# A change to a kernel

A Trainium2 kernel in Tile for eight cores. Each change is traced through the code before it is run; then its result is given, and at the end why.

## The inputs

From the reference program:

~~~python
D_MODEL = 2048
BATCH = 1
SEQ = 512
DEPTH = 2
N_MIXERS = 2
N_FOX = (DEPTH + 1) // 2
N_RWKV = DEPTH // 2
FOX_HEAD_DIM = 64
FOX_HEADS = D_MODEL // FOX_HEAD_DIM
Q_BLOCK = 128
RWKV_HEAD_DIM = 64
RWKV_HEADS = D_MODEL // RWKV_HEAD_DIM
DECAY_LORA = max(32, int(round(1.8 * math.sqrt(D_MODEL) / 32)) * 32)
ICLR_LORA = max(32, int(round(1.8 * math.sqrt(D_MODEL) / 32)) * 32)
VRES_LORA = max(32, int(round(1.3 * math.sqrt(D_MODEL) / 32)) * 32)
N_SHIFT_MIX = 6
NORM_EPS = 1e-6
LNX_EPS = 64e-5
kernel_name = "fox_rwkv7_interleaved_adaln_trunk"
_drawn_inputs = setup_float32
def setup_float32(seed: int = 0) -> dict:
    key = jax.random.key(0)
    ks = iter(jax.random.split(key, 40))
    D, H = D_MODEL, FOX_HEADS
    def nrm(shape, scale):
        return jax.random.normal(next(ks), shape, jnp.float32) * scale
    def uni(shape, lo, hi):
        return jax.random.uniform(next(ks), shape, jnp.float32, minval=lo, maxval=hi)
    return {
        "x": nrm((BATCH, SEQ, D), 1.0),
        "c": nrm((BATCH, D), 1.0),
        "norm_w": 1.0 + nrm((DEPTH, D), 0.02),
        "w_mod": nrm((DEPTH, D, 3 * D), D ** -0.5),
        "b_mod": nrm((DEPTH, 3 * D), 0.02),
        "fox_w_in": nrm((N_FOX, D, 4 * D + H), D ** -0.5),
        "fox_b_f": uni((N_FOX, H), 1.0, 4.0),
        "fox_q_norm_w": 1.0 + nrm((N_FOX, FOX_HEAD_DIM), 0.02),
        "fox_k_norm_w": 1.0 + nrm((N_FOX, FOX_HEAD_DIM), 0.02),
        "fox_w_out": nrm((N_FOX, D, D), D ** -0.5),
        "rwkv_mu": uni((N_RWKV, N_SHIFT_MIX, D), 0.0, 1.0),
        "rwkv_w_in": nrm((N_RWKV, 4, D, D), D ** -0.5),
        "rwkv_w0": uni((N_RWKV, D), -6.0, -1.0),
        "rwkv_w1": nrm((N_RWKV, D, DECAY_LORA), D ** -0.5),
        "rwkv_w2": nrm((N_RWKV, DECAY_LORA, D), 0.5 * DECAY_LORA ** -0.5),
        "rwkv_a0": nrm((N_RWKV, D), 0.1),
        "rwkv_a1": nrm((N_RWKV, D, ICLR_LORA), D ** -0.5),
        "rwkv_a2": nrm((N_RWKV, ICLR_LORA, D), 0.5 * ICLR_LORA ** -0.5),
        "rwkv_v0": nrm((N_RWKV, D), 0.1),
        "rwkv_v1": nrm((N_RWKV, D, VRES_LORA), D ** -0.5),
        "rwkv_v2": nrm((N_RWKV, VRES_LORA, D), 0.5 * VRES_LORA ** -0.5),
        "rwkv_k_k": 0.85 + nrm((N_RWKV, D), 0.02),
        "rwkv_k_a": 1.0 + nrm((N_RWKV, D), 0.02),
        "rwkv_r_k": nrm((N_RWKV, RWKV_HEADS, RWKV_HEAD_DIM), 0.1),
        "rwkv_lnx_w": 1.0 + nrm((N_RWKV, D), 0.02),
        "rwkv_lnx_b": nrm((N_RWKV, D), 0.02),
        "rwkv_w_out": nrm((N_RWKV, D, D), D ** -0.5),
    }
def setup_float32(seed=0):
    import zlib
    import numpy as np
    out = dict(_drawn_inputs(seed))
    spreads = {}
    factors = {'norm_w': 3.114,
     'fox_q_norm_w': 8.0,
     'fox_k_norm_w': 8.0,
     'rwkv_a0': 3.169,
     'rwkv_v0': 2.924,
     'rwkv_lnx_w': 40.631,
     'rwkv_lnx_b': 39.123,
     'rwkv_k_k': 4.902,
     'rwkv_k_a': 2.676}
    for name, (base, spread) in spreads.items():
        noise = np.random.default_rng([zlib.crc32(name.encode()), seed]).standard_normal(out[name].shape)
        drawn = base * np.exp(spread * noise) if base else spread * noise
        out[name] = __import__('jax').numpy.asarray(drawn.astype(out[name].dtype))
    for name, factor in factors.items():
        out[name] = (out[name] * factor).astype(out[name].dtype)
    return out
def setup_inputs():
    return {k: jnp.asarray(v).astype(jnp.bfloat16) for k, v in setup_float32(0).items()}
~~~

## The kernel

This version passes the check below.

~~~python
import math
import numpy as np
import ml_dtypes
from concourse import mybir
import concourse.bass as bass
BF = mybir.dt.bfloat16
F32 = mybir.dt.float32
F16 = mybir.dt.float16
ALU = mybir.AluOpType
ACT = mybir.ActivationFunctionType
AX = mybir.AxisListType
RG = [list(range(8))]
C8 = ("core_a", "core_b", "hbm")
LNEXP = "natural_log_exp_and_others"
def input_shard_spec():
    s1 = (None, C8)
    return {
        "rwkv_mu": (None, None, C8),
        "rwkv_w_in": (None, None, None, C8),
        "rwkv_w1": (None, C8, None),
        "rwkv_a1": (None, C8, None),
        "rwkv_v1": (None, C8, None),
        "rwkv_w2": (None, None, C8),
        "rwkv_a2": (None, None, C8),
        "rwkv_v2": (None, None, C8),
        "rwkv_w0": s1, "rwkv_a0": s1, "rwkv_v0": s1,
        "rwkv_k_k": s1, "rwkv_k_a": s1, "rwkv_r_k": (None, C8, None),
        "rwkv_lnx_w": s1, "rwkv_lnx_b": s1,
        "rwkv_w_out": (None, None, C8),
        "fox_w_out": (None, None, C8),
        "fox_b_f": s1,
    }
def _const_table():
    p = np.arange(128)[:, None]
    j = np.arange(128)[None, :]
    q = p % 64
    j64 = np.arange(64)[None, :]
    cols, off = [], {}
    n = 0
    def add(name, a):
        nonlocal n
        a = np.broadcast_to(np.asarray(a, np.float32), (128, a.shape[1]))
        off[name] = (n, n + a.shape[1])
        cols.append(a)
        n += a.shape[1]
    add("id", (p == j) * 1.0)
    add("blk", (p // 64 == j // 64) * 1.0)
    add("cen", (p == j) * 1.0 - (p // 64 == j // 64) / 64.0)
    add("caus", np.where(j > p, -1e30, 0.0))
    add("idc", (q == j64) * 1.0)
    add("ls", (q > j64) * 1.0)
    add("us", (q < j64) * 1.0)
    add("ui", (q <= j64) * 1.0)
    for b in (1, 2, 4, 8, 16, 32):
        add("lv%d" % b, (((q // b) % 2 == 1) & (q // b - 1 == j64 // b)) * 1.0)
    add("lvt1", ((j64 % 2 == 1) & (q == j64 - 1)) * 1.0)
    for h in range(4):
        add("sel%d" % h, ((p % 32 == h) & (p < 96)) * np.ones((1, 128)))
    return np.concatenate(cols, axis=1).astype(ml_dtypes.bfloat16), off
def kernel(tc, ins, outs):
    nc = tc.nc
    V, A, G, T = nc.vector, nc.scalar, nc.gpsimd, nc.tensor
    tab_np, off = _const_table()
    NT = tab_np.shape[1]
    tab = nc.inline_tensor(tab_np, name="const_tab")
    out = outs[0][0]
    def exchange(dst, src, pattern, kind):
        with tc.collective(replica_groups=RG, shared_outs=[dst], sems=1) as cc:
            (r,) = cc.sems
            inc = cc.remote_dma_broadcast_einops(dst, src, remote_sem=r, **{kind: pattern})
            cc.wait_inc(r, inc, acquire=[dst])
    from contextlib import ExitStack
    with tc.sbuf_pool(name="k", bufs=1) as kp, tc.sbuf_pool(name="w", bufs=1) as wp, \
            tc.sbuf_pool(name="fox", bufs=2) as fx, tc.psum_pool(name="ps", bufs=1) as pp:
        es = ExitStack()
        ea = es.enter_context(tc.sbuf_pool(name="early", bufs=2, reuse_waits="tile"))
        def big(shape, dt=BF):
            return fx.tile(shape, dt, name="bigt", tag="A", bufs=6)
        def ps(X, shape=(128, 512), dt=F32, tag="w"):
            return pp.tile(list(shape), dt, name="pst", tag=tag + X, bufs={"w": 3, "y": 1}[tag])
        pid = nc.sync.partition_id()
        ld = nc.sync.dma_start
        ch = lambda a: a.rearrange("(k p) -> k p", p=128)
        rc = kp.tile([16, 128], BF, name="rc")
        ld(out=rc[:], in_=ch(ins["c"][0]))
        ctab = kp.tile([128, NT], BF, name="ctab")
        cb = lambda n: ctab[:, off[n][0]:off[n][1]]
        ld(out=ctab[:, 0:128], in_=tab[:, 0:128])
        rb = kp.tile([20, 128], BF, name="rb")
        nc.scalar.preload_act_table_set(LNEXP)
        wmv = [ins["w_mod"][l].rearrange("(k p) n -> p k n", p=128) for l in range(2)]
        wm0 = [big([128, 8, 512]) for _ in range(2)]
        for half in range(2):
            for j in range(2):
                ld(out=wm0[half][:, :, j * 256:(j + 1) * 256],
                   in_=wmv[0][:, half * 8:half * 8 + 8, bass.ds(pid * 256 + j * 2048, 256)])
        for half in range(2):
            ld(out=rb[16 + half * 2:18 + half * 2, :], in_=ch(ins["b_mod"][0][bass.ds(pid * 256 + half * 2048, 256)]))
        ld(out=rb[0:16, :], in_=ch(ins["norm_w"][0]))
        xs = [big([128, 2, 2048]) for _ in range(2)]
        xsrc = lambda t: ins["x"][0][t * 128:(t + 1) * 128, :]
        for t in range(2):
            ld(out=xs[0][:, t, :], in_=xsrc(t))
        rr = kp.tile([38, 128], BF, name="rr")
        rq = kp.tile([2, 128], BF, name="rq")
        idb = cb("id")
        idf = kp.tile([128, 128], F32, name="idf")
        V.tensor_copy(out=idf[:], in_=idb)
        idh = kp.tile([128, 128], F16, name="idh")
        V.tensor_scalar(out=idh[:], in0=idb, scalar1=1.0, scalar2=None, op0=ALU.mult)
        ones = kp.tile([128, 128], BF, name="ones")
        G.memset(ones[:], 1.0)
        zeroc = kp.tile([128, 1], F32, name="zeroc")
        G.memset(zeroc[:], 0.0)
        eps_t = kp.tile([128, 1], F32, name="eps_t")
        V.memset(eps_t[:], 1e-6)
        lxe = kp.tile([128, 1], F32, name="lxe")
        V.memset(lxe[:], 64e-5)
        lnb = kp.tile([128, 1], F32, name="lnb")
        V.memset(lnb[:], 0.5 * math.log(2.0 ** 20))
        col = kp.tile([128, 76], F32, name="col")
        def cols(src, n, a):
            p = ps("B", (128, n), BF)
            T.transpose(p[:], src[:], idb[0:n, 0:n])
            V.tensor_copy(out=col[:, a:a + n], in_=p[:])
        cols(rc, 16, 0)
        th = kp.tile([128, 16], F32, name="thc")
        cact = kp.tile([128, 16], F16, name="cact")
        V.tensor_scalar(out=th[:], in0=col[:, 0:16], scalar1=-80.0, scalar2=None, op0=ALU.max)
        A.activation(out=th[:], in_=th[:], func=ACT.Exp, scale=-1.0)
        V.tensor_scalar(out=th[:], in0=th[:], scalar1=1.0, scalar2=None, op0=ALU.add)
        V.reciprocal(out=th[:], in_=th[:])
        V.tensor_tensor(out=cact[:], in0=th[:], in1=col[:, 0:16], op=ALU.mult)
        cols(rb, 20, 16)
        pm = ps("A", (128, 4))
        for b in range(4):
            for k in range(16):
                T.matmul(pm[:, b:b + 1], lhsT=wm0[k // 8][:, k % 8, b * 128:(b + 1) * 128], rhs=cact[:, k:k + 1], start=(k == 0), stop=(k == 15))
        mod0 = kp.tile([128, 4], F32, name="mod0")
        V.tensor_tensor(out=mod0[:], in0=pm[:], in1=col[:, 32:36], op=ALU.add)
        mall = kp.tile([128, 8, 4], F32, name="mall")
        exchange(mall[:], mod0[:], "R p f -> S p R f", "repeat")
        g0 = kp.tile([128, 8, 2], F32, name="g0")
        V.tensor_copy(out=xs[1][0:1, 0, 0:1], in_=mod0[0:1, 0:1])
        V.tensor_copy(out=xs[1][0:1, 1, 0:1], in_=mod0[0:1, 0:1])
        for t in range(2):
            ld(out=xs[1][:, t, :], in_=xsrc(2 + t))
        fwv = ins["fox_w_in"][0].rearrange("(k p) n -> p k n", p=128)
        fw = []
        for j in range(2):
            fw.append(big([128, 16, 256]))
            if j == 0:
                V.tensor_copy(out=fw[0][0:1, 0, 0:1], in_=mod0[0:1, 0:1])
                V.tensor_copy(out=fw[0][0:1, 8, 0:1], in_=mod0[0:1, 0:1])
            if j == 1:
                ld(out=ctab[:, 128:NT], in_=tab[:, 128:NT])
                for i, n in enumerate(("fox_q_norm_w", "fox_k_norm_w")):
                    for r in range(2):
                        ld(out=rq[i:i + 1, r * 64:r * 64 + 64], in_=ins[n][0:1, :])
                ld(out=rr[10:22, :], in_=ins["rwkv_mu"][0].rearrange("i (k p) -> (i k) p", p=128))
            for half in range(2):
                ld(out=fw[j][:, half * 8:half * 8 + 8, :], in_=fwv[:, half * 8:half * 8 + 8, bass.ds(pid * 256 + j * 2048, 256)])
        wf = ea.tile([128, 16, 4], BF, name="wf", bufs=1)
        ld(out=wf[:], in_=fwv[:, :, bass.ds(pid * 4 + 8192, 4)])
        bft = kp.tile([1, 4], BF, name="bft")
        ld(out=bft[:], in_=ins["fox_b_f"][0:1, :])
        for j in range(2, 4):
            fw.append(big([128, 16, 256]))
            ld(out=fw[j][:], in_=fwv[:, :, bass.ds(pid * 256 + j * 2048, 256)])
        def rstd(dst, src, n, nm):
            t1 = kp.tile([128, n], F32, name=nm + "a")
            A.activation(out=t1[:], in_=src, func=ACT.Ln, scale=1.0 / 2048, bias=eps_t[:])
            A.activation(out=dst, in_=t1[:], func=ACT.Exp, scale=-0.5)
        hT = ea.tile([128, 16, 512], F16, name="hT", bufs=1)
        junk = ea.tile([128, 1024], BF, name="junk", bufs=1)
        junk2 = ea.tile([128, 1024], BF, name="junk2", bufs=1)
        def stats(hf):
            ssq = kp.tile([128, 2, 2], F32, name="ssq%d" % hf)
            for t in range(2):
                A.activation(out=junk[:], in_=xs[hf][:, t, 0:1024], func=ACT.Square, accum_out=ssq[:, t, 0:1])
                V.scalar_tensor_tensor(out=junk2[:], in0=xs[hf][:, t, 1024:2048], scalar=1.0, in1=xs[hf][:, t, 1024:2048], op0=ALU.mult, op1=ALU.mult, accum_out=ssq[:, t, 1:2])
            sst = kp.tile([128, 2], F32, name="sst%d" % hf)
            V.tensor_tensor(out=sst[:], in0=ssq[:, :, 0], in1=ssq[:, :, 1], op=ALU.add)
            rx = kp.tile([128, 2], F32, name="rx%d" % hf)
            rstd(rx[:], sst[:], 2, "rx%d" % hf)
            return rx
        rxs = [stats(0)]
        V.scalar_tensor_tensor(out=g0[:], in0=mall[:, :, 2:4], scalar=1.0, in1=col[:, 16:32].rearrange("p (r b) -> p r b", b=2), op0=ALU.add, op1=ALU.mult)
        tc.no_sync_barrier()
        rxs.append(stats(1))
        for hf in range(2):
            dg = ea.tile([128, 2, 128], F16, name="dg")
            rx = rxs[hf]
            for t in range(2):
                V.tensor_scalar(out=dg[:, t, :], in0=idb, scalar1=rx[:, t:t + 1], scalar2=None, op0=ALU.mult)
            for k2 in range(8):
                pt = ps("AB"[k2 % 2], (128, 2, 256))
                for kk in range(2):
                    k = k2 * 2 + kk
                    for t in range(2):
                        T.matmul(pt[:, kk, t * 128:(t + 1) * 128], lhsT=xs[hf][:, t, k * 128:(k + 1) * 128], rhs=dg[:, t, :], start=True, stop=True, skip_group_check=True)
                for kk in range(2):
                    k = k2 * 2 + kk
                    o = hT[:, k, hf * 256:(hf + 1) * 256]
                    if k2 % 2 == 0:
                        A.activation(out=o, in_=pt[:, kk, :], func=ACT.Identity, scale=g0[:, k // 2, k % 2:k % 2 + 1], bias=mall[:, k // 2, k % 2:k % 2 + 1])
                    else:
                        V.tensor_scalar(out=o, in0=pt[:, kk, :], scalar1=g0[:, k // 2, k % 2:k % 2 + 1], scalar2=mall[:, k // 2, k % 2:k % 2 + 1], op0=ALU.mult, op1=ALU.add)
        wmr = []
        for l, m in ((0, 2), (1, 0), (1, 1), (1, 2)):
            d = big([128, 16, 256])
            ld(out=d[:], in_=wmv[l][:, :, bass.ds(pid * 256 + m * 2048, 256)])
            wmr.append(d)
        xo = ea.tile([128, 4, 256], BF, name="xo", bufs=1)
        ld(out=xo[:], in_=ins["x"][0].rearrange("(t p) d -> p t d", p=128)[:, :, bass.ds(pid * 256, 256)])
        wout0 = fx.tile([128, 16, 256], BF, name="wout0", bufs=1)
        ld(out=wout0[:], in_=ins["fox_w_out"][0].rearrange("(k p) n -> p k n", p=128))
        l1w = wp.tile([128, 2, 256], BF, name="l1w")
        for n, o, w in (("rwkv_w1", 0, 96), ("rwkv_a1", 96, 96), ("rwkv_v1", 192, 64)):
            ld(out=l1w[:, :, o:o + w], in_=ins[n][0].rearrange("(k p) n -> p k n", p=128))
        l2w = wp.tile([96, 3, 256], BF, name="l2w")
        for i, (n, w) in enumerate((("rwkv_w2", 96), ("rwkv_a2", 96), ("rwkv_v2", 64))):
            ld(out=l2w[0:w, i, :], in_=ins[n][0])
        for i, (l, m) in enumerate(((0, 2), (1, 0), (1, 1), (1, 2))):
            ld(out=rr[2 * i:2 * i + 2, :], in_=ch(ins["b_mod"][l][bass.ds(pid * 256 + m * 2048, 256)]))
        ld(out=rr[8:10, :], in_=ch(ins["norm_w"][1][bass.ds(pid * 256, 256)]))
        for i, n in enumerate(("rwkv_w0", "rwkv_a0", "rwkv_v0", "rwkv_k_k", "rwkv_k_a", "rwkv_r_k", "rwkv_lnx_w", "rwkv_lnx_b")):
            src = ins[n][0]
            if n == "rwkv_r_k":
                src = src.rearrange("h n -> (h n)")
            ld(out=rr[22 + 2 * i:24 + 2 * i, :], in_=ch(src))
        rwv = ins["rwkv_w_in"][0].rearrange("j (k p) n -> j p k n", p=128)
        rw = {j: wp.tile([128, 16, 256], BF, name="rw%d" % j) for j in range(4)}
        wout1 = wp.tile([128, 16, 256], BF, name="wout1")
        def late_loads(gate):
            for j in (1, 2, 0, 3):
                V.tensor_copy(out=rw[j][0:1, 0, 0:1], in_=gate)
            V.tensor_copy(out=wout1[0:1, 0, 0:1], in_=gate)
            for j in (1, 2, 0, 3):
                ld(out=rw[j][:], in_=rwv[j])
            ld(out=wout1[:], in_=ins["rwkv_w_out"][0].rearrange("(k p) n -> p k n", p=128))
        cols(rq, 2, 74)
        def proj(X, lhs, rhs, m=128, tag="w"):
            p = ps(X, tag=tag)
            for k in range(16):
                T.matmul(p[0:m, :], lhsT=lhs(k), rhs=rhs(k), start=(k == 0), stop=(k == 15))
            return p
        qk = {}
        for j, nm in ((0, "q"), (1, "k")):
            dst = fx.tile([128, 2, 512], F16, name="qk" + nm, bufs=1)
            qk[nm] = dst
            wcol = kp.tile([128, 1], F32, name="wc" + nm)
            V.tensor_scalar(out=wcol[:], in0=col[:, 74 + j:75 + j], scalar1=(0.125 if nm == "q" else 1.0), scalar2=None, op0=ALU.mult)
            for b in range(2):
                p = proj("A", lambda k: fw[j][:, k, b * 128:(b + 1) * 128], lambda k: hT[:, k, :])
                sq = ea.tile([128, 512], BF, name="sq")
                A.activation(out=sq[:], in_=p[:], func=ACT.Square)
                pn = ps("B")
                T.matmul(pn[:], lhsT=cb("blk"), rhs=sq[:], start=True, stop=True)
                ln = ea.tile([128, 512], F32, name="ln")
                A.activation(out=ln[:], in_=pn[:], func=ACT.Ln, scale=1.0 / 64, bias=eps_t[:])
                rs = ea.tile([128, 512], F32, name="rs")
                A.activation(out=rs[:], in_=ln[:], func=ACT.Exp, scale=-0.5)
                V.scalar_tensor_tensor(out=dst[:, b, :], in0=p[:], scalar=wcol[:], in1=rs[:], op0=ALU.mult, op1=ALU.mult)
        tc.no_sync_barrier()
        wf3 = ea.tile([128, 16, 68], BF, name="wf3", bufs=1)
        G.memset(wf3[:], 0.0)
        for i in range(3):
            G.tensor_copy(out=wf3[:, :, i * 32:i * 32 + 4], in_=wf[:])
        pf = proj("A", lambda k: wf3[:, k, :], lambda k: hT[:, k, :], 68)
        pb = ps("B", (128, 1))
        b3 = kp.tile([1, 68], BF, name="b3")
        G.memset(b3[:], 0.0)
        for i in range(3):
            G.tensor_copy(out=b3[0:1, i * 32:i * 32 + 4], in_=bft[:])
        T.matmul(pb[0:68, :], lhsT=b3[:], rhs=ones[0:1, 0:1], start=True, stop=True)
        bf_c = kp.tile([128, 1], F32, name="bf_c")
        V.tensor_copy(out=bf_c[0:68, :], in_=pb[0:68, :])
        fab = ea.tile([68, 512], F32, name="fab", bufs=1)
        fmn = ea.tile([68, 512], F32, name="fmn", bufs=1)
        A.activation(out=fab[:], in_=pf[0:68, :], func=ACT.Abs, bias=bf_c[0:68, :])
        A.activation(out=fab[:], in_=fab[:], func=ACT.Exp, scale=-1.0)
        A.activation(out=fab[:], in_=fab[:], func=ACT.Ln, bias=1.0)
        V.tensor_scalar(out=fmn[:], in0=pf[0:68, :], scalar1=bf_c[0:68, :], scalar2=0.0, op0=ALU.add, op1=ALU.min)
        cum = ea.tile([68, 512], F32, name="cum", bufs=1)
        V.tensor_tensor_scan(out=cum[:], data0=fmn[:], data1=fab[:], initial=0.0, op0=ALU.add, op1=ALU.subtract)
        chi = ea.tile([68, 512], BF, name="chi", bufs=1)
        cmd = ea.tile([68, 512], BF, name="cmd", bufs=1)
        cr = fx.tile([68, 512], BF, name="cr", bufs=1)
        V.tensor_scalar(out=chi[:], in0=cum[:], scalar1=-1.0, scalar2=None, op0=ALU.mult)
        V.scalar_tensor_tensor(out=fmn[:], in0=cum[:], scalar=-1.0, in1=chi[:], op0=ALU.mult, op1=ALU.subtract)
        V.tensor_copy(out=cmd[:], in_=fmn[:])
        V.tensor_copy(out=cr[0:32, :], in_=chi[0:32, :])
        V.tensor_copy(out=cr[32:64, :], in_=cmd[32:64, :])
        V.tensor_tensor(out=cr[64:68, :], in0=fmn[64:68, :], in1=cmd[64:68, :], op=ALU.subtract)
        vT = kp.tile([128, 2, 512], BF, name="vT")
        vtok = fx.tile([128, 4, 256], BF, name="vtok", bufs=1)
        for b in range(2):
            p = proj("A", lambda k: fw[2][:, k, b * 128:(b + 1) * 128], lambda k: hT[:, k, :])
            A.activation(out=vT[:, b, :], in_=p[:], func=ACT.Copy)
            pt = ps("B", (128, 4, 128), BF)
            for t in range(4):
                T.transpose(pt[:, t, :], vT[:, b, t * 128:(t + 1) * 128], idb)
            V.tensor_copy(out=vtok[:, :, b * 128:(b + 1) * 128], in_=pt[:])
        tc.no_sync_barrier()
        ogs, oall, pos = [], [], []
        zs = fx.tile([128, 2, 512], BF, name="zs", bufs=1)
        def sigmoid(zc):
            A.activation(out=zc, in_=zc, func=ACT.Exp, scale=-1.0)
            A.activation(out=zc, in_=zc, func=ACT.Ln, bias=1.0)
            A.activation(out=zc, in_=zc, func=ACT.Exp, scale=-1.0)
        def zfox(hf):
            p = ps("B", (128, 2, 256), tag="y")
            for b in range(2):
                for k in range(16):
                    T.matmul(p[:, b, :], lhsT=fw[3][:, k, b * 128:(b + 1) * 128], rhs=hT[:, k, hf * 256:(hf + 1) * 256], start=(k == 0), stop=(k == 15), skip_group_check=True)
                    if k % 4 == 3:
                        yield
            tz = ea.tile([128, 2, 256], F32, name="ln")
            V.tensor_scalar(out=tz[:], in0=p[:], scalar1=-80.0, scalar2=None, op0=ALU.max)
            sigmoid(tz[:])
            V.tensor_tensor(out=zs[:, :, hf * 256:(hf + 1) * 256], in0=tz[:], in1=p[:], op=ALU.mult)
            yield
        units = [(0, [0, 2]), (0, [1, 3]), (1, [0, 2]), (1, [1, 3])] + [(i, [h]) for i in (2, 3) for h in range(4)]
        def score(u):
            i, hs = units[u]
            n, nk = len(hs), (i + 1) * 128
            s = ps("A", (128, n, nk))
            for j, h in enumerate(hs):
                b, hp = h // 2, h % 2
                P = slice(hp * 64, hp * 64 + 64)
                T.matmul(s[:, j, :], lhsT=cb("sel%d" % h)[0:68, :], rhs=cr[:, 0:nk], start=True, stop=False, skip_group_check=True)
                T.matmul(s[:, j, nk - 128:nk], lhsT=idb, rhs=cb("caus"), start=False, stop=False, skip_group_check=True)
                T.matmul(s[:, j, :], lhsT=qk["q"][P, b, i * 128:(i + 1) * 128], rhs=qk["k"][P, b, 0:nk], start=False, stop=True, skip_group_check=True)
            nm = fx.tile([128, n], F32, name="nm", bufs=3)
            V.tensor_reduce(out=nm[:], in_=s[:], axis=AX.X, op=ALU.max, negate=True)
            return s, nm
        def expo(u, s, nm):
            i, hs = units[u]
            n, nk = len(hs), (i + 1) * 128
            pr = fx.tile([128, n, nk], F16, name="pr", bufs=3)
            rsum = fx.tile([128, n], F32, name="rsum", bufs=3)
            for j in range(n):
                A.activation(out=pr[:, j, :], in_=s[:, j, :], func=ACT.Exp, bias=nm[:, j:j + 1], accum_out=rsum[:, j:j + 1])
            return pr, rsum
        def diag(u, rsum):
            n = len(units[u][1])
            ri = fx.tile([128, n], F32, name="ri", bufs=3)
            V.reciprocal(out=ri[:], in_=rsum[:])
            dgi = fx.tile([128, n, 128], F16, name="dgi", bufs=2)
            for j in range(n):
                V.tensor_scalar(out=dgi[:, j, :], in0=idh[:], scalar1=ri[:, j:j + 1], scalar2=None, op0=ALU.mult)
            return dgi
        def trans(u, pr, dgi):
            i, hs = units[u]
            n, nk = len(hs), (i + 1) * 128
            pt = ps("A", (128, n, nk))
            for j in range(n):
                for kb in range(i + 1):
                    T.matmul(pt[:, j, kb * 128:(kb + 1) * 128], lhsT=pr[:, j, kb * 128:(kb + 1) * 128], rhs=dgi[:, j, :], start=True, stop=True, skip_group_check=True)
            return pt
        def evac(u, pt):
            i, hs = units[u]
            n, nk = len(hs), (i + 1) * 128
            pT = fx.tile([128, n, nk], F16, name="pT", bufs=2)
            if u % 3 != 2:
                A.activation(out=pT[:], in_=pt[:], func=ACT.Copy)
            else:
                V.tensor_copy(out=pT[:], in_=pt[:])
            return pT
        def pvmm(u, pT):
            i, hs = units[u]
            if i % 2 == 0 and hs[0] == 0:
                pos.append(ps("A", (128, 2, 256), tag="y"))
            for j, h in enumerate(hs):
                b, hp = h // 2, h % 2
                P = slice(hp * 64, hp * 64 + 64)
                for kb in range(i + 1):
                    T.matmul(pos[-1][P, b, (i % 2) * 128:(i % 2) * 128 + 128], lhsT=vtok[:, kb, h * 64:(h + 1) * 64], rhs=pT[:, j, kb * 128:(kb + 1) * 128], start=(kb == 0), stop=(kb == i), skip_group_check=True)
        def finish_og(hf):
            og = fx.tile([128, 2, 256], BF, name="og", bufs=2)
            V.tensor_tensor(out=og[:], in0=pos[-1][:], in1=zs[:, :, hf * 256:(hf + 1) * 256], op=ALU.mult)
            oa = big([128, 8, 2, 256])
            exchange(oa[:], og[:], "R p b t -> S p R b t", "repeat")
            oall.append(oa)
            return og
        def attention():
            ex = expo(0, *score(0))
            pT = None
            for u in range(len(units)):
                nx = score(u + 1) if u + 1 < len(units) else None
                yield
                if u > 0:
                    pvmm(u - 1, pT)
                if u == 4:
                    yield "half"
                dgi = diag(u, ex[1])
                pt = trans(u, ex[0], dgi)
                ex = expo(u + 1, *nx) if nx else None
                pT = evac(u, pt)
            pvmm(len(units) - 1, pT)
            yield "half"
        def run(*gens):
            gens = list(gens)
            while gens:
                for g in list(gens):
                    try:
                        next(g)
                    except StopIteration:
                        gens.remove(g)
        modr = kp.tile([128, 8], F32, name="modr")
        g1 = kp.tile([128, 2], F32, name="g1")
        grow = kp.tile([128, 256], F32, name="grow")
        xoT = fx.tile([128, 2, 512], BF, name="xoT", bufs=1)
        ka = kp.tile([128, 4], F32, name="ka")
        def modrest():
            cols(rr, 38, 36)
            V.tensor_copy(out=ka[:, 0:2], in_=col[:, 66:68])
            V.tensor_scalar(out=ka[:, 2:4], in0=col[:, 66:68], scalar1=-1.0, scalar2=1.0, op0=ALU.mult, op1=ALU.add)
            for b in range(2):
                pt = ps("B", (128, 4, 128), BF)
                for t in range(4):
                    T.transpose(pt[:, t, :], xo[:, t, b * 128:(b + 1) * 128], idb)
                A.activation(out=xoT[:, b, :], in_=pt[:].rearrange("p t c -> p (t c)"), func=ACT.Copy)
                yield
            prm = ps("B", (128, 8))
            for b in range(8):
                for k in range(16):
                    T.matmul(prm[:, b:b + 1], lhsT=wmr[b // 2][:, k, (b % 2) * 128:(b % 2) * 128 + 128], rhs=cact[:, k:k + 1], start=(k == 0), stop=(k == 15))
                    if k == 15:
                        yield
            V.tensor_tensor(out=modr[:], in0=prm[:], in1=col[:, 36:44], op=ALU.add)
            V.scalar_tensor_tensor(out=g1[:], in0=modr[:, 4:6], scalar=1.0, in1=col[:, 44:46], op0=ALU.add, op1=ALU.mult)
            yield
            pg = ps("B", (128, 256))
            for b in range(2):
                T.matmul(pg[:, b * 128:(b + 1) * 128], lhsT=modr[:, 6 + b:7 + b].broadcast_to([128, 128]), rhs=idf[:], start=True, stop=True)
            A.activation(out=grow[:], in_=pg[:], func=ACT.Copy)
            yield
        ga = attention()
        zg = zfox(0)
        while True:
            r = next(ga)
            for _ in range(3):
                next(zg, None)
            if r == "half":
                break
        run(zg)
        og0 = finish_og(0)
        fill = [modrest(), zfox(1)]
        for n in range(4):
            next(ga)
            for _ in range(6):
                if fill and next(fill[0], "end") == "end":
                    fill.pop(0)
            if n == 0:
                late_loads(og0[0:1, 0, 0:1])
        for g in fill:
            run(g)
        es.close()
        wk = es.enter_context(tc.sbuf_pool(name="rwk", bufs=2, reuse_waits="tile"))
        c1 = -math.exp(-0.5)
        ce = lambda a: a.rearrange("p b (c t) -> p b c t", t=64)
        mb = lambda n: cb(n).unsqueeze(1).broadcast_to([128, 8, 64])
        idq = cb("idc")
        HP = [slice(0, 64), slice(64, 128)]
        hlast = kp.tile([128, 2, 2], F16, name="hlast")
        V.memset(hlast[:], 0.0)
        S = kp.tile([128, 2, 64], F32, name="S")
        V.memset(S[:], 0.0)
        Sb0 = kp.tile([128, 2, 64], BF, name="Sb0")
        V.memset(Sb0[:], 0.0)
        state = {"Sb": Sb0}
        def f32t():
            return wk.tile([128, 2, 256], F32, name="f32t", bufs=4)
        def b16t():
            return wk.tile([128, 2, 256], BF, name="b16t", bufs=5)
        mids = {}
        def mid(hf):
            X = "BA"[hf]
            d = mids[hf] = {}
            px = ps(X, (128, 2, 256), tag="y")
            yield
            for c in range(2):
                for r in range(8):
                    if hf == 0 and r % 4 == 0 and (c or r):
                        yield
                    for b in range(2):
                        T.matmul(px[:, c, :], lhsT=wout0[:, r * 2 + b, c * 128:(c + 1) * 128], rhs=oall[hf][:, r, b, :], start=(r == 0 and b == 0), stop=(r == 7 and b == 1), skip_group_check=True)
            yield "px"
            x1T = wk.tile([128, 2, 256], F32, name="x1T", bufs=1)
            for c in range(2):
                V.scalar_tensor_tensor(out=x1T[:, c, :], in0=px[:, c, :], scalar=modr[:, c:c + 1], in1=xoT[:, c, hf * 256:(hf + 1) * 256], op0=ALU.mult, op1=ALU.add)
            sqx = b16t()
            A.activation(out=sqx[:], in_=x1T[:], func=ACT.Square)
            pss = ps(X, (128, 2))
            for t in range(2):
                for c in range(2):
                    T.matmul(pss[:, t:t + 1], lhsT=sqx[:, c, t * 128:(t + 1) * 128], rhs=ones[:, 0:1], start=(c == 0), stop=(c == 1))
            st1 = kp.tile([128, 2], F32, name="st1%d" % hf)
            V.tensor_copy(out=st1[:], in_=pss[:])
            sta = kp.tile([128, 8, 2], F32, name="sta%d" % hf)
            exchange(sta[:], st1[:], "R p f -> S p R f", "repeat")
            gx = f32t()
            for c in range(2):
                A.activation(out=gx[:, c, :], in_=x1T[:, c, :], func=ACT.Copy, scale=g1[:, c:c + 1])
            x1k = wk.tile([128, 2, 256], F32, name="x1k", bufs=2)
            pt = ps(X, (128, 2, 256))
            for c in range(2):
                for t in range(2):
                    T.transpose(pt[:, t, c * 128:(c + 1) * 128], x1T[:, c, t * 128:(t + 1) * 128], idf[:])
            A.activation(out=x1k[:], in_=pt[:], func=ACT.Copy)
            d["x1k"] = x1k
            yield
            sts = kp.tile([128, 2], F32, name="sts%d" % hf)
            V.tensor_reduce(out=sts[:], in_=sta[:].rearrange("p r t -> p t r"), axis=AX.X, op=ALU.add)
            r1 = kp.tile([128, 2], F32, name="r1%d" % hf)
            rstd(r1[:], sts[:], 2, "r1%d" % hf)
            pr1 = ps(X, (128, 256))
            for t in range(2):
                T.matmul(pr1[:, t * 128:(t + 1) * 128], lhsT=r1[:, t:t + 1].broadcast_to([128, 128]), rhs=idf[:], start=True, stop=True)
            hq = wk.tile([128, 2, 258], F16, name="hq", bufs=1)
            V.tensor_copy(out=hq[:, :, 0:2], in_=hlast[:])
            for c in range(2):
                V.tensor_tensor(out=gx[:, c, :], in0=gx[:, c, :], in1=pr1[:], op=ALU.mult)
                V.tensor_scalar(out=hq[:, c, 2:258], in0=gx[:, c, :], scalar1=modr[:, 2 + c:3 + c], scalar2=None, op0=ALU.add)
            if hf == 0:
                V.tensor_copy(out=hlast[:], in_=hq[:, :, 256:258])
            xx = wk.tile([128, 2, 256], F16, name="xx", bufs=1)
            V.tensor_tensor(out=xx[:], in0=hq[:, :, 1:257], in1=hq[:, :, 2:258], op=ALU.subtract)
            def mixof(i):
                m = wk.tile([128, 2, 256], F16, name="mix", bufs=3)
                for c in range(2):
                    V.tensor_scalar(out=m[:, c, :], in0=xx[:, c, :], scalar1=col[:, 46 + 2 * i + c:47 + 2 * i + c], scalar2=None, op0=ALU.mult)
                V.tensor_tensor(out=m[:], in0=m[:], in1=hq[:, :, 2:258], op=ALU.add)
                return m
            def gather(i, m):
                g = big([128, 8, 2, 256], F16)
                exchange(g[:], m[:], "R p b t -> S p R b t", "repeat")
                d[i] = g
            lpart = wk.tile([96, 3, 256], BF, name="lpart", bufs=1)
            if hf == 0:
                V.memset(lpart[:, 2, :], 0.0)
            state["lpart"] = lpart
            def lora1(m, idx, o, w):
                p = ps(X, (128, 256))
                for c in range(2):
                    T.matmul(p[0:w, :], lhsT=l1w[:, c, o:o + w], rhs=m[:, c, :], start=(c == 0), stop=(c == 1))
                if w < 96:
                    V.memset(lpart[64:96, idx, :], 0.0)
                A.activation(out=lpart[0:w, idx, :], in_=p[0:w, :], func=ACT.Copy)
            gather(2, mixof(2))
            lora1(mixof(1), 0, 0, 96)
            lora1(mixof(4), 1, 96, 96)
            mv = mixof(3)
            lora1(mv, 2, 192, 64)
            lrec = wk.tile([96, 8, 3, 32], BF, name="lrec", bufs=1)
            exchange(lrec[:], lpart[:], "R p j (S t) -> S p R j t", "rearrange")
            yield
            lsum = wk.tile([96, 3, 32], F32, name="lsum", bufs=1)
            V.tensor_reduce(out=lsum[:], in_=lrec[:].rearrange("p r j t -> p j t r"), axis=AX.X, op=ALU.add)
            lhid = wk.tile([96, 3, 32], BF, name="lhid", bufs=1)
            lt = kp.tile([96, 32], F32, name="lt%d" % hf)
            V.tensor_scalar(out=lt[:], in0=lsum[:, 0, :], scalar1=-40.0, scalar2=None, op0=ALU.max)
            A.activation(out=lt[:], in_=lt[:], func=ACT.Exp, scale=-2.0)
            V.tensor_scalar(out=lt[:], in0=lt[:], scalar1=1.0, scalar2=None, op0=ALU.add)
            V.reciprocal(out=lt[:], in_=lt[:])
            V.tensor_scalar(out=lhid[:, 0, :], in0=lt[:], scalar1=2.0, scalar2=-1.0, op0=ALU.mult, op1=ALU.add)
            V.tensor_copy(out=lhid[:, 1:3, :], in_=lsum[:, 1:3, :])
            hall = wk.tile([96, 8, 3, 32], BF, name="hall", bufs=2)
            exchange(hall[:], lhid[:], "R p j t -> S p R j t", "repeat")
            d["hall"] = hall
            gather(3, mv)
            gather(0, mixof(0))
            mz = mixof(5)
            yield
            gather(5, mz)
            yield
        def rwkv(hf):
            X = "BA"[hf]
            d = mids[hf]
            def t2(nm, dt=BF, bufs=2):
                return wk.tile([128, 2, 256], dt, name=nm, bufs=bufs)
            def projh(j, i):
                p = ps(X, (128, 2, 256), tag="y")
                for b in range(2):
                    for k in range(16):
                        T.matmul(p[:, b, :], lhsT=rw[j][:, k, b * 128:(b + 1) * 128], rhs=d[i][:, k // 2, k % 2, :], start=(k == 0), stop=(k == 15), skip_group_check=True)
                return p
            def lora2(idx, w):
                p = ps(X, (128, 2, 256))
                for b in range(2):
                    T.matmul(p[:, b, :], lhsT=l2w[0:w, idx, b * 128:(b + 1) * 128], rhs=d["hall"][0:w, :, idx, :], start=True, stop=True, skip_group_check=True)
                return p
            def blk(rhs):
                p = ps(X, (128, 2, 256))
                T.matmul(p[:].rearrange("p b t -> p (b t)"), lhsT=cb("blk"), rhs=rhs[:].rearrange("p b t -> p (b t)"), start=True, stop=True)
                return p
            Ep = wk.tile([128, 2, 4, 65], BF, name="Ep", bufs=2)
            En = wk.tile([128, 2, 4, 64], BF, name="En", bufs=1)
            Ft = kp.tile([128, 2, 5], F32, name="Ft%d" % hf)
            p = lora2(0, 96)
            tw = f32t()
            for b in range(2):
                V.tensor_scalar(out=tw[:, b, :], in0=p[:, b, :], scalar1=col[:, 58 + b:59 + b], scalar2=-80.0, op0=ALU.add, op1=ALU.max)
            sigmoid(tw[:])
            p = lora2(1, 96)
            tha = f32t()
            for b in range(2):
                V.tensor_scalar(out=tha[:, b, :], in0=p[:, b, :], scalar1=col[:, 60 + b:61 + b], scalar2=-80.0, op0=ALU.add, op1=ALU.max)
            sigmoid(tha[:])
            sa = t2("sa", bufs=1)
            V.tensor_copy(out=sa[:], in_=tha[:])
            tha = sa
            yield
            cum_ = wk.tile([128, 2, 258], F32, name="cumS", bufs=1)
            V.memset(cum_[:, :, 0:1], 0.0)
            for b in range(2):
                V.tensor_tensor_scan(out=cum_[:, b, 1:257], data0=zeroc[:].broadcast_to([128, 256]), data1=tw[:, b, :], initial=0.0, op0=ALU.add, op1=ALU.add)
            D = wk.tile([128, 2, 4, 65], F32, name="D", bufs=1)
            cs = cum_[:, :, 0:256].rearrange("p b (c t) -> p b c t", t=64)
            ref = cs[:, :, :, 32:33]
            V.tensor_tensor(out=D[:, :, :, 0:64], in0=cs, in1=ref.broadcast_to([128, 2, 4, 64]), op=ALU.subtract)
            V.tensor_tensor(out=D[:, :, :, 64:65], in0=cum_[:, :, 1:257].rearrange("p b (c t) -> p b c t", t=64)[:, :, :, 63:64], in1=ref, op=ALU.subtract)
            A.activation(out=Ep[:], in_=D[:], func=ACT.Exp, scale=c1)
            A.activation(out=En[:], in_=D[:, :, :, 1:65], func=ACT.Exp, scale=-c1)
            fd = wk.tile([128, 2, 5], F32, name="fd", bufs=1)
            V.tensor_tensor(out=fd[:, :, 0:3], in0=cs[:, :, 1:4, 32], in1=cs[:, :, 0:3, 32], op=ALU.subtract)
            V.tensor_copy(out=fd[:, :, 3:4], in_=D[:, :, 3, 64:65])
            V.tensor_copy(out=fd[:, :, 4:5], in_=cs[:, :, 0, 32:33])
            A.activation(out=Ft[:], in_=fd[:], func=ACT.Exp, scale=c1)
            yield
            pk = projh(1, 2)
            yield
            kkr, sq = b16t(), b16t()
            kkn, Am, Bm, Km, kpr = b16t(), t2("Am"), t2("Bm"), t2("Km"), t2("kpr")
            kf = b16t()
            for b in range(2):
                A.activation(out=kkr[:, b, :], in_=pk[:, b, :], func=ACT.Copy, scale=col[:, 64 + b:65 + b])
                A.activation(out=sq[:, b, :], in_=pk[:, b, :], func=ACT.Square, scale=col[:, 64 + b:65 + b])
                V.tensor_scalar(out=kf[:, b, :], in0=tha[:, b, :], scalar1=ka[:, b:b + 1], scalar2=ka[:, 2 + b:3 + b], op0=ALU.mult, op1=ALU.add)
            V.tensor_tensor(out=kpr[:], in0=pk[:], in1=kf[:], op=ALU.mult)
            pn = blk(sq)
            mx = f32t()
            V.tensor_scalar(out=mx[:], in0=pn[:], scalar1=1e-24, scalar2=None, op0=ALU.max)
            A.activation(out=mx[:], in_=mx[:], func=ACT.Ln, scale=float(2.0 ** 20))
            rs = b16t()
            A.activation(out=rs[:], in_=mx[:], func=ACT.Exp, scale=-0.5, bias=lnb[:])
            V.tensor_tensor(out=kkn[:], in0=kkr[:], in1=rs[:], op=ALU.mult)
            V.tensor_tensor(out=ce(Am[:]), in0=ce(kkn[:]), in1=Ep[:, :, :, 0:64], op=ALU.mult)
            na = b16t()
            V.scalar_tensor_tensor(out=na[:], in0=tha[:], scalar=-1.0, in1=kkn[:], op0=ALU.mult, op1=ALU.mult)
            V.tensor_tensor(out=ce(Bm[:]), in0=ce(na[:]), in1=En[:], op=ALU.mult)
            V.tensor_tensor(out=ce(Km[:]), in0=ce(kpr[:]), in1=En[:], op=ALU.mult)
            def m4(nm, dt=BF, bufs=2):
                return wk.tile([128, 8, 64], dt, name=nm, bufs=bufs)
            def prod(lhs, rhs):
                p = ps(X, (128, 8, 64))
                for j in range(8):
                    for P in HP:
                        T.matmul(p[P, j, :], lhsT=lhs(P, j), rhs=rhs(P, j), start=True, stop=True, skip_group_check=True)
                return p
            def fm(t):
                return lambda P, j: t[P, j // 4, (j % 4) * 64:(j % 4) * 64 + 64]
            def cm(t):
                return lambda P, j: t[P, j, :]
            Lm, X_, Y, MT, QB, QK = m4("Lm", bufs=1), m4("X", bufs=1), m4("Y"), m4("MT"), m4("QB"), m4("QK")
            yield
            p = prod(fm(Bm), fm(Am))
            V.tensor_tensor(out=Y[:], in0=p[:], in1=mb("lvt1"), op=ALU.mult)
            V.tensor_tensor(out=Y[:], in0=Y[:], in1=mb("idc"), op=ALU.add)
            p = prod(fm(Am), fm(Bm))
            V.tensor_tensor(out=Lm[:], in0=p[:], in1=mb("ls"), op=ALU.mult)
            Lo = {l: wk.tile([128, 8, 64], BF, name="Lo", bufs=3) for l in (2, 4, 8, 16, 32)}
            V.tensor_tensor(out=Lo[2][:], in0=Lm[:], in1=mb("lv2"), op=ALU.mult)
            V.tensor_tensor(out=X_[:], in0=Lm[:], in1=mb("lv1"), op=ALU.mult)
            V.tensor_tensor(out=X_[:], in0=X_[:], in1=mb("idc"), op=ALU.add)
            for l in (4, 8, 16, 32):
                V.tensor_tensor(out=Lo[l][:], in0=Lm[:], in1=mb("lv%d" % l), op=ALU.mult)
            yield
            for l in (2, 4, 8, 16, 32):
                p = prod(cm(Lo[l]), cm(Y))
                PT = m4("PT", bufs=1)
                A.activation(out=PT[:], in_=p[:], func=ACT.Copy)
                py_ = prod(cm(X_), cm(PT))
                px_ = prod(cm(PT), cm(X_)) if l < 32 else None
                V.tensor_tensor(out=Y[:], in0=py_[:], in1=Y[:], op=ALU.add)
                if px_ is not None:
                    V.tensor_tensor(out=X_[:], in0=px_[:], in1=X_[:], op=ALU.add)
                yield
            yield "levels"
            pv = projh(2, 3)
            yield
            p = lora2(2, 64)
            tv = f32t()
            for b in range(2):
                V.tensor_scalar(out=tv[:, b, :], in0=p[:, b, :], scalar1=col[:, 62 + b:63 + b], scalar2=-80.0, op0=ALU.add, op1=ALU.max)
            sigmoid(tv[:])
            vv = t2("vv")
            dd = f32t()
            V.tensor_tensor(out=dd[:], in0=vT[:, :, hf * 256:(hf + 1) * 256], in1=pv[:], op=ALU.subtract)
            V.tensor_tensor(out=dd[:], in0=tv[:], in1=dd[:], op=ALU.mult)
            V.tensor_tensor(out=vv[:], in0=dd[:], in1=pv[:], op=ALU.add)
            yield
            BF_, KF_ = b16t(), b16t()
            Bk, Kk, Vk = m4("Bk"), m4("Kk"), m4("Vk")
            fb = Ft[:, :, 0:4].unsqueeze(3).broadcast_to([128, 2, 4, 64])
            V.tensor_tensor(out=ce(BF_[:]), in0=ce(Bm[:]), in1=fb, op=ALU.mult)
            V.tensor_tensor(out=ce(KF_[:]), in0=ce(Km[:]), in1=fb, op=ALU.mult)
            for src, dst in ((BF_, Bk), (KF_, Kk), (vv, Vk)):
                p = prod(fm(src), lambda P, j: idq[P, :])
                A.activation(out=dst[:], in_=p[:], func=ACT.Copy)
            p = prod(fm(Km), fm(Am))
            V.tensor_tensor(out=MT[:], in0=p[:], in1=mb("us"), op=ALU.mult)
            yield
            prr = projh(0, 0)
            yield
            Rm, bon, rk = t2("Rm"), t2("bon"), b16t()
            V.tensor_tensor(out=ce(Rm[:]), in0=ce(prr[:]), in1=Ep[:, :, :, 1:65], op=ALU.mult)
            for b in range(2):
                V.scalar_tensor_tensor(out=rk[:, b, :], in0=prr[:, b, :], scalar=col[:, 68 + b:69 + b], in1=kpr[:, b, :], op0=ALU.mult, op1=ALU.mult)
            p = blk(rk)
            V.tensor_tensor(out=bon[:], in0=p[:], in1=vv[:], op=ALU.mult)
            p = prod(fm(Bm), fm(Rm))
            V.tensor_tensor(out=QB[:], in0=p[:], in1=mb("ui"), op=ALU.mult)
            p = prod(fm(Km), fm(Rm))
            V.tensor_tensor(out=QK[:], in0=p[:], in1=mb("ui"), op=ALU.mult)
            yield
            pz = projh(3, 5)
            yield
            zc = f32t()
            V.tensor_scalar(out=zc[:], in0=pz[:], scalar1=-80.0, scalar2=None, op0=ALU.max)
            sigmoid(zc[:])
            zs1 = t2("zs1", bufs=1)
            V.tensor_tensor(out=zs1[:], in0=zc[:], in1=pz[:], op=ALU.mult)
            yield "chain"
            Sb = state["Sb"]
            if hf == 1:
                Sn = wk.tile([128, 2, 64], BF, name="Sb")
                for b in range(2):
                    V.tensor_scalar(out=Sn[:, b, :], in0=S[:, b, :], scalar1=Ft[:, b, 4:5], scalar2=None, op0=ALU.mult)
                    V.tensor_scalar(out=S[:, b, :], in0=S[:, b, :], scalar1=Ft[:, b, 4:5], scalar2=None, op0=ALU.mult)
                Sb = Sn
            py = ps(X, (128, 2, 256), tag="y")
            for c in range(4):
                pgc = ps(X, (128, 2, 64))
                for b in range(2):
                    j, o = b * 4 + c, slice(c * 64, c * 64 + 64)
                    for P in HP:
                        T.matmul(pgc[P, b, :], lhsT=MT[P, j, :], rhs=Vk[P, j, :], start=True, stop=False, skip_group_check=True)
                        T.matmul(pgc[P, b, :], lhsT=Am[P, b, o], rhs=Sb[P, b, :], start=False, stop=True, skip_group_check=True)
                Gs = wk.tile([128, 2, 64], BF, name="Gs")
                V.tensor_copy(out=Gs[:], in_=pgc[:])
                pu = ps(X, (128, 2, 64))
                for b in range(2):
                    for P in HP:
                        T.matmul(pu[P, b, :], lhsT=Y[P, b * 4 + c, :], rhs=Gs[P, b, :], start=True, stop=True, skip_group_check=True)
                Us = wk.tile([128, 2, 64], BF, name="Us")
                V.tensor_copy(out=Us[:], in_=pu[:])
                if not (hf == 1 and c == 3):
                    pd = ps(X, (128, 2, 64))
                    for b in range(2):
                        for P in HP:
                            T.matmul(pd[P, b, :], lhsT=Kk[P, b * 4 + c, :], rhs=Vk[P, b * 4 + c, :], start=True, stop=False, skip_group_check=True)
                            T.matmul(pd[P, b, :], lhsT=Bk[P, b * 4 + c, :], rhs=Us[P, b, :], start=False, stop=True, skip_group_check=True)
                    Sn = wk.tile([128, 2, 64], BF, name="Sb")
                    for b in range(2):
                        V.scalar_tensor_tensor(out=Sn[:, b, :], in0=S[:, b, :], scalar=Ft[:, b, c:c + 1], in1=pd[:, b, :], op0=ALU.mult, op1=ALU.add)
                    for b in range(2):
                        V.scalar_tensor_tensor(out=S[:, b, :], in0=S[:, b, :], scalar=Ft[:, b, c:c + 1], in1=pd[:, b, :], op0=ALU.mult, op1=ALU.add)
                for b in range(2):
                    o = slice(c * 64, (c + 1) * 64)
                    for P in HP:
                        T.matmul(py[P, b, o], lhsT=Sb[P, b, :], rhs=Rm[P, b, o], start=True, stop=False, skip_group_check=True)
                        T.matmul(py[P, b, o], lhsT=Vk[P, b * 4 + c, :], rhs=QK[P, b * 4 + c, :], start=False, stop=False, skip_group_check=True)
                        T.matmul(py[P, b, o], lhsT=Us[P, b, :], rhs=QB[P, b * 4 + c, :], start=False, stop=True, skip_group_check=True)
                Sb = Sn
                yield
            state["Sb"] = Sb
            yb = b16t()
            A.activation(out=yb[:], in_=py[:], func=ACT.Copy)
            pc = ps(X, (128, 2, 256))
            T.matmul(pc[:].rearrange("p b t -> p (b t)"), lhsT=cb("cen"), rhs=yb[:].rearrange("p b t -> p (b t)"), start=True, stop=True)
            sq = b16t()
            A.activation(out=sq[:], in_=pc[:], func=ACT.Square)
            pvv = blk(sq)
            ln = f32t()
            A.activation(out=ln[:], in_=pvv[:], func=ACT.Ln, scale=1.0 / 64, bias=lxe[:])
            A.activation(out=ln[:], in_=ln[:], func=ACT.Exp, scale=-0.5)
            yg = t2("yg", bufs=1)
            for b in range(2):
                V.scalar_tensor_tensor(out=ln[:, b, :], in0=pc[:, b, :], scalar=col[:, 70 + b:71 + b], in1=ln[:, b, :], op0=ALU.mult, op1=ALU.mult)
                V.scalar_tensor_tensor(out=ln[:, b, :], in0=ln[:, b, :], scalar=col[:, 72 + b:73 + b], in1=bon[:, b, :], op0=ALU.add, op1=ALU.add)
            V.tensor_tensor(out=yg[:], in0=ln[:], in1=zs1[:], op=ALU.mult)
            ya = big([128, 8, 2, 256])
            exchange(ya[:], yg[:], "R p b t -> S p R b t", "repeat")
            yield "yg"
            for t in range(2):
                pf2 = ps(X, (128, 256))
                for r in range(8):
                    for b in range(2):
                        T.matmul(pf2[:], lhsT=ya[:, r, b, t * 128:(t + 1) * 128], rhs=wout1[:, r * 2 + b, :], start=(r == 0 and b == 0), stop=(r == 7 and b == 1))
                xo2 = wk.tile([128, 256], F32, name="xo2", bufs=1)
                V.tensor_tensor(out=xo2[:], in0=pf2[:], in1=grow[:], op=ALU.mult)
                x2 = wk.tile([128, 256], BF, name="x2", bufs=1)
                V.tensor_tensor(out=x2[:], in0=xo2[:], in1=d["x1k"][:, t, :], op=ALU.add)
                fa = big([128, 8, 256])
                exchange(fa[:], x2[:], "R p f -> S p R f", "repeat")
                row = (hf * 2 + t) * 128
                nc.sync.dma_start(out=out[row:row + 128, :], in_=fa[:].rearrange("p r f -> p (r f)"))
        def upto(g, tag):
            while next(g) != tag:
                pass
        def mix(g, tag, h, htag):
            a = b = False
            while not (a and b):
                if not a:
                    a = next(g) == tag
                if not b:
                    b = next(h) == htag
        m0, m1 = mid(0), mid(1)
        a = b = False
        next(m0)
        while not (a and b):
            if not a:
                a = next(ga) == "half"
            if not b:
                b = next(m0) == "px"
        next(m0)
        tc.no_sync_barrier()
        finish_og(1)
        next(m0)
        tc.no_sync_barrier()
        next(m0)
        tc.no_sync_barrier()
        upto(m1, "px")
        r0 = rwkv(0)
        next(r0)
        next(m1)
        for _ in range(4):
            next(r0)
        next(m1)
        next(m0)
        next(r0)
        next(m1)
        next(m1)
        upto(r0, "levels")
        r1 = rwkv(1)
        mix(r0, "chain", r1, "levels")
        mix(r0, "yg", r1, "chain")
        upto(r1, "yg")
        run(r0)
        run(r1)
        es.close()
~~~

## The check

Each version is built for the chip and then run in the instruction-level simulator with its race detector on. The run must end, and the outputs must be finite and agree with the reference within bounds. A version can fail by a data race, a semaphore race, a deadlock, NaN or inf, wrong values, a read of memory that it has not written, or a refusal by the build. The simulator fills memory that was never written with NaN and refuses most reads of bytes that still belong to an earlier tile. Tile gives a tile its slot at its first write; tiles of one tag take their slots in the order in which the code first writes them, while other ready work may be reordered; a deadlock over slots is found when the kernel is built.

## Change 1, to the kernel above

~~~diff
--- before.py
+++ after.py
@@ -671,17 +671,20 @@
             V.tensor_tensor(out=Y[:], in0=Y[:], in1=mb("idc"), op=ALU.add)
             p = prod(fm(Am), fm(Bm))
             V.tensor_tensor(out=Lm[:], in0=p[:], in1=mb("ls"), op=ALU.mult)
-            Lo = {l: wk.tile([128, 8, 64], BF, name="Lo", bufs=3) for l in (2, 4, 8, 16, 32)}
-            V.tensor_tensor(out=Lo[2][:], in0=Lm[:], in1=mb("lv2"), op=ALU.mult)
+            Lo = {}
+            def lower(l):
+                Lo[l] = wk.tile([128, 8, 64], BF, name="Lo", bufs=4)
+                V.tensor_tensor(out=Lo[l][:], in0=Lm[:], in1=mb("lv%d" % l), op=ALU.mult)
+            lower(2)
             V.tensor_tensor(out=X_[:], in0=Lm[:], in1=mb("lv1"), op=ALU.mult)
             V.tensor_tensor(out=X_[:], in0=X_[:], in1=mb("idc"), op=ALU.add)
-            for l in (4, 8, 16, 32):
-                V.tensor_tensor(out=Lo[l][:], in0=Lm[:], in1=mb("lv%d" % l), op=ALU.mult)
             yield
             for l in (2, 4, 8, 16, 32):
                 p = prod(cm(Lo[l]), cm(Y))
                 PT = m4("PT", bufs=1)
                 A.activation(out=PT[:], in_=p[:], func=ACT.Copy)
+                if l < 32:
+                    lower(2 * l)
                 py_ = prod(cm(X_), cm(PT))
                 px_ = prod(cm(PT), cm(X_)) if l < 32 else None
                 V.tensor_tensor(out=Y[:], in0=py_[:], in1=Y[:], op=ALU.add)
@@ -808,6 +811,7 @@
                 exchange(fa[:], x2[:], "R p f -> S p R f", "repeat")
                 row = (hf * 2 + t) * 128
                 nc.sync.dma_start(out=out[row:row + 128, :], in_=fa[:].rearrange("p r f -> p (r f)"))
+                yield
         def upto(g, tag):
             while next(g) != tag:
                 pass
@@ -829,26 +833,42 @@
         next(m0)
         tc.no_sync_barrier()
         finish_og(1)
-        next(m0)
+        r0, r1 = rwkv(0), rwkv(1)
+        def seg(*gens):
+            for g in gens:
+                next(g, None)
+            tc.no_sync_barrier()
+        seg(m0)
+        seg(m0)
+        upto(m1, "px")
         tc.no_sync_barrier()
-        next(m0)
-        tc.no_sync_barrier()
-        upto(m1, "px")
-        r0 = rwkv(0)
-        next(r0)
-        next(m1)
-        for _ in range(4):
-            next(r0)
-        next(m1)
-        next(m0)
-        next(r0)
-        next(m1)
-        next(m1)
-        upto(r0, "levels")
-        r1 = rwkv(1)
-        mix(r0, "chain", r1, "levels")
-        mix(r0, "yg", r1, "chain")
-        upto(r1, "yg")
-        run(r0)
-        run(r1)
+        seg(m1, r0)
+        seg(r0)
+        seg(r0)
+        seg(m1, r0)
+        seg(m1, r0)
+        seg(m0, r0)
+        seg(r0, r1)
+        seg(r0, r1)
+        seg(r0, r1)
+        seg(r0, r1)
+        seg(r0, r1)
+        seg(r0, m1, r1)
+        seg(r0, r1)
+        seg(r0, r1)
+        seg(r0, r1)
+        seg(r0, r1)
+        seg(r0, r1)
+        seg(r0, r1)
+        seg(r0, r1)
+        seg(r0, r1)
+        seg(r0, r1)
+        seg(r0, r1)
+        seg(r0, r1)
+        seg(r1)
+        seg(r1)
+        seg(r1, r0)
+        seg(r1, r0)
+        seg(r1, r0)
+        run(r1, r0)
         es.close()
~~~

### Trace

1. The diff, hunk by hunk.
 - Hunk 1: the five `Lo` tiles (tag `Lo`, bf16 [128, 8, 64], 1024 B) go from `bufs=3`, all written before the levels, to `bufs=4`. Each is now written by `lower(l)`: `lower(2)` in the setup segment, `lower(2 * l)` inside level l. This touches `Lm`, `cb("lv…")`, VectorE.
 - Hunk 2: a bare `yield` after each output DMA of `rwkv`.
 - Hunk 3: the driver. `r0, r1` are created earlier, and `seg` advances generators by one segment and then calls `tc.no_sync_barrier()`. The interleaving of `m0`, `m1`, `r0`, `r1` changes. This touches the order of first writes in the tags `A`, `mix`, `f32t`, `b16t`, the `bufs=1` tags, PSUM tags `wA/wB/yA/yB`, and `state["Sb"]`.

2. Segments of `rwkv`. s1 is lora2 and `sa`; s2 `cum_`, `D`, `Ep`, `En`, `Ft`; s3 `projh(1, 2)`; s4 `Am`/`Bm`/`Km`; s5 `Y`, `Lm`, `X_`; s6 to s10 levels 2, 4, 8, 16, 32; s11 "levels"; s12 `projh(2, 3)`; s13 `vv`; s14 `Bk`/`Kk`/`Vk`/`MT`; s15 `projh(0, 0)`; s16 `Rm`, `QB`, `QK`; s17 `projh(3, 5)`; s18 `zs1`, "chain"; s19 to s22 chain c=0..3; s23 `yg`; s24 and s25 the two outputs; s26 the end.
 For `mid` after "px": Ya ends after `x1k`, Yb after the `lrec` exchange, Yc after `hall`, gathers 3 and 0 and `mz`, Yd after gather 5.

3. The driver by hand. `next(m0)` before `finish_og(1)` is m0 Ya. Then `seg(m0)` Yb, `seg(m0)` Yc, m1 to "px". Then: (m1 Ya, r0 s1), r0 s2, r0 s3, (m1 Yb, r0 s4), (m1 Yc, r0 s5), (m0 Yd, r0 s6). Five `seg(r0, r1)` give r0 s7..s11 with r1 s1..s5. `seg(r0, m1, r1)` gives r0 s12, m1 Yd, r1 s6. Eleven more give r0 s13..s23 with r1 s7..s17. Then r1 s18, r1 s19, (r1 s20, r0 s24), (r1 s21, r0 s25), (r1 s22, r0 s26). `run(r1, r0)` finishes r1; r0 raises StopIteration and is removed. Every segment is issued once.

4. Is each value produced before its reader is issued? `d = mids[hf]` runs at the first `next`; `mids[1]` is set in `upto(m1, "px")`. r1 s1 reads `d["hall"]` from m1 Yc, two segments earlier. r1 s3 reads `d[2]` (m1 Yb), r1 s12 `d[3]`, r1 s15 `d[0]` (both Yc), r1 s17 `d[5]` (Yd, with r0 s12). r0 s17 reads `d[5]` from m0 Yd, with r0 s6. No KeyError and no unwritten read.

5. Does r1 take up the recurrence state too early? `state["Sb"] = Sb` is the first line of r0 s23, in the last of the eleven; `Sb = state["Sb"]` runs in r1 s19, two segments later. The `S` updates of r0 end in s22, so r1's scaling of `S` by `Ft[:, b, 4:5]` follows all four. `hlast` is written in m0 Yb and read in m1 Yb.

6. Tag `A`, 6 slots. Before the segments: `oall[1]`, then g2, g3, g0 of half 0. `oall[1]` dies in m1 "px"; g2 of half 0 dies at r0 s3. m1 Yb adds g2', m1 Yc adds g3' and g0': live g3, g0, g2', g3', g0' = 5. m0 Yd adds g5 = 6, exactly full. r1 s3 (with r0 s9) frees g2' and r0 s12 frees g3 before m1 Yd asks for g5': 4 + 1 = 5. r0 s15, r0 s17, r1 s12 and r1 s15 release g0, g5, g3', g0'. `ya` at r0 s23 finds only g5' alive. No first write waits for a reader issued later.

7. Tag `mix`, 3 slots. `mz` of m0 is held from Yc until m0 Yd, now after both m1 Yb and m1 Yc. m1 Yb has two other slots: mix 2 and mix 1, then mix 4 and `mv` into the slots these release after their exchange and lora1. m1 Yc: `gather(3, mv)` comes first, mix 0 takes the slot of mix 4, `mz'` takes that of `mv` or mix 0. Held: `mz`, `mz'`, at most one more. Slots come from a free pool, so the long-held `mz` blocks no particular successor. Closed.

8. The `bufs=1` tags, last reader of half 0 against first writer of half 1.
 - `sa`: r0 s4 against r1 s1 (with r0 s7). `En`, `cumS`, `D`, `fd`: at latest r0 s4 against r1 s2 (r0 s8).
 - `Lm`: last read is now `lower(32)` in r0 s9, later than before; r1 s5 writes it with r0 s11. `X`: last read r0 s10, r1 s5 follows. `PT`: r0 s10 against r1 s6 (r0 s12).
 - `zs1`: read in r0 s23; r1 s18 is the first lone `seg(r1)`. One segment earlier would have been tight; it is not.
 - `hq`, `xx`, `lrec`, `lpart`, `lsum`, `lhid`: m0 finishes with them in Yc, before m1 Yb. `yg`, `xo2`, `x2`: sequential.

9. `f32t` (4): m1 `gx` spans Ya to Yb, beside r0 `tw` (s1 to s2) and `tha`: 3. Later at most `tw` of r1 plus a short tile. `b16t` (5): every tile dies in its own segment; s4 first-writes kkr, sq, kf, rs, kkn, na, and kkr's, sq's and kf's readers precede `na`. `Sb` (2): the c=3 tile of r0 has no reader in r1, which replaces it from `S`.

10. `Lo` with 4 slots: level l reads `Lo[l]` in `prod(cm(Lo[l]), cm(Y))`, issued after its `lower`. Lo[2], 4, 8, 16 take four slots; Lo[32] needs Lo[2], whose reader is level 2. r1's Lo[2] in s5 follows r0's level 32. The operands are bf16 SBUF tensors on VectorE, as before, all starting at partition 0. The values are unchanged, since `Lm` is not rewritten.

11. PSUM. Half 0 uses `B`, half 1 `A`. `yB`: px, pk, pv, prr, pz, py in turn, each read before the next write. `yA`: `pos` is read in `finish_og(1)`, before m1 px, then r1's own. m0 Yd and m1 Yd take no PSUM tile. `w` tiles die within a segment; a level uses three (p, py_, px_) of 3. Tile orders same-bank accesses of two engines within a tile, and two live tiles never share a bank.

12. Space: +1024 B, and the total is large, so it is added up (32 B padding per partition). `k`: 11552. `w`: 1024 + 1536 + 32768 + 8192 = 43520. `fox`: 49152 big, 8192 wout0, 4096 qk, 1024 cr, 4096 vtok and zs, 3072 pr, 1024 dgi, 2048 pT, 2048 og, 2048 xoT, 288 small = 77088. `rwk`, with `early` closed before it: 80672 including 4096 for `Lo`. Sum 212832 B. The Trainium skill gives about 208 KiB usable per partition. It fits, with almost nothing to spare. Any reserve for builder constants is not visible in the printed lines; that is the one remaining doubt.

13. The added final `yield` leaves `ya` and `d["x1k"]` live a little longer; `ya` of half 0 dies in r0 s25, with one `A` slot more in use than needed. The collectives are issued in one program order on all eight cores.

14. Weighing: no lifetime crosses its slot supply and every name is bound before use. The riskiest new access is g5 of m0 filling the sixth `A` slot after three gathers of m1; `pk = projh(1, 2)` of r0, already issued, closes it by freeing g2. The narrow SBUF margin is the main way to a refusal. The forecast is a pass.

Verdict before the run: it passes the check (chance of passing: 77 in 100).

### Result

The version passed the check.

## Why change 1 passed

A near version deadlocked:

~~~text
concourse.bass_interp.DeadlockException: Deadlock detected!
Tile Lo_1674 (needed by I-1681, InstTensorTensor from kernel.py::679) is waiting for a slot of tag 'Lo' (without tag= or offset=, a tile's tag is its name) of pool 'rwk' (bufs=3); all of that tag's slots are held by Lo_1671, Lo_1672, Lo_1673.
If the tiles on a line above must be live at the same time, raise bufs= for their tag or give some of them another tag.
Core 0, ins I-1682, InstTensorTensor from kernel.py::679 deadlocked waiting for instruction I-1681, InstTensorTensor from kernel.py::679 to start in instruction I-1682
[cut]
~~~

From that version to this one:

~~~diff
--- before.py
+++ after.py
@@ -672,10 +672,11 @@
             p = prod(fm(Am), fm(Bm))
             V.tensor_tensor(out=Lm[:], in0=p[:], in1=mb("ls"), op=ALU.mult)
-            Lo = {l: wk.tile([128, 8, 64], BF, name="Lo", bufs=3) for l in (2, 4, 8, 16, 32)}
-            V.tensor_tensor(out=Lo[2][:], in0=Lm[:], in1=mb("lv2"), op=ALU.mult)
+            Lo = {}
+            def lower(l):
+                Lo[l] = wk.tile([128, 8, 64], BF, name="Lo", bufs=4)
+                V.tensor_tensor(out=Lo[l][:], in0=Lm[:], in1=mb("lv%d" % l), op=ALU.mult)
+            lower(2)
             V.tensor_tensor(out=X_[:], in0=Lm[:], in1=mb("lv1"), op=ALU.mult)
             V.tensor_tensor(out=X_[:], in0=X_[:], in1=mb("idc"), op=ALU.add)
-            for l in (4, 8, 16, 32):
-                V.tensor_tensor(out=Lo[l][:], in0=Lm[:], in1=mb("lv%d" % l), op=ALU.mult)
             yield
             for l in (2, 4, 8, 16, 32):
@@ -683,4 +684,6 @@
                 PT = m4("PT", bufs=1)
                 A.activation(out=PT[:], in_=p[:], func=ACT.Copy)
+                if l < 32:
+                    lower(2 * l)
                 py_ = prod(cm(X_), cm(PT))
                 px_ = prod(cm(PT), cm(X_)) if l < 32 else None
@@ -846,10 +849,10 @@
         seg(m1, r0)
         seg(m0, r0)
-        seg(m1, r0, r1)
-        seg(r0, r1)
-        seg(r0, r1)
-        seg(r0, r1)
-        seg(r0, r1)
-        seg(r0, r1)
+        seg(r0, r1)
+        seg(r0, r1)
+        seg(r0, r1)
+        seg(r0, r1)
+        seg(r0, r1)
+        seg(r0, m1, r1)
         seg(r0, r1)
         seg(r0, r1)
~~~

The tag that failed in the near version is `Lo`, where each `seg` ends in `tc.no_sync_barrier()`. By the message, a tile that needs a slot waits while other tiles hold all of them; a slot is released only after the readers of its tile.

The near version wrote all five `Lo` tiles in one segment with `bufs=3`. Its readers, `p = prod(cm(Lo[l]), cm(Y))`, come after the `yield`, so behind the barrier that `seg` issues. The message says `Lo_1674` waits while `Lo_1671`, `Lo_1672`, `Lo_1673` hold every slot. One line creates the five tiles of a half in a row, so by their consecutive numbers these are the fourth tile and the first three of one half; the message does not name the readers. The first kernel has the same five writes and three slots, but no barrier between those writes and their readers, so the readers could be scheduled before the fourth write.

The passing version writes one tile before the barrier, `lower(2)`, and each next one by `lower(2 * l)` inside level `l`, one level ahead of its reader. Four slots hold 2, 4, 8, 16; `Lo[32]` comes after the reader of `Lo[2]`, three barriers earlier. The next half's `lower(2)` is in r1 s5, beside r0 s11, after r0's last level in s10.

The shift of `m1` in the driver also differs; the printed part of the message does not name it. By the count of step 6 it matters too: without the shift, g5' would ask for a seventh `A` slot while g3, g0, g5, g2', g3' and g0' hold the six.

On a chip. No chip run of this version is shown, and a pass in the simulator leaves that open.

The trace in hindsight. The forecast was right. Step 10 decided it: it counts the `Lo` slots and places the reader of `Lo[2]` before the fifth write. It does not say that the barriers made the old five writes impossible.

Step 6 holds in "m1 Yd asks for g5': 4 + 1 = 5". After g2' and g3 go, g0, g3', g0' and g5 remain, and r0 s12 is issued before m1 Yd in the same `seg`. Its "`ya` at r0 s23 finds only g5' alive" is true as well: r1 s17, which reads g5', is issued after r0 s23 in the same `seg`.

Step 9 is right in "every tile dies in its own segment": no `b16t` tile crosses a yield.

Step 7's "Slots come from a free pool" is how Tile gives out slots; step 12 left builder reserves open, and the build settles that it fits.

To carry over. When scheduling barriers are added between generator segments, count for each tag the tiles first written before a barrier whose readers come after it, and compare with `bufs`.
